# A change to a kernel

A Trainium2 kernel in raw Bass. Each change is traced through the code before it is run; then its result is given, and at the end why.

## The inputs

From the reference program:

~~~python
D_MODEL = 1024
BATCH = 1
SEQ = 2048
DEPTH = 2
GRID_W = 64
CTX_LEN = 256
N_MIXERS = 2
N_A = (DEPTH + 1) // 2
N_B = DEPTH // 2
N_HEADS = 8
NOPE_DIM = 128
ROPE_DIM = 64
V_DIM = 128
Q_LORA = 384
KV_LORA = 256
ATTN_W = N_HEADS * V_DIM
MLA_IN = Q_LORA + KV_LORA + ROPE_DIM + ATTN_W
ROPE_BASE = 10000.0
Q_BLOCK = 128
CONV_W = D_MODEL
CONV_K = 31
CONV_PAD = CONV_K // 2
EPS = 1e-6
kernel_name = "hybrid_mla_conformer_prefix_dit"
_drawn_inputs = setup_inputs
def setup_inputs(seed: int = 0) -> dict:
    key = jax.random.key(seed)
    ks = iter(jax.random.split(key, 32))
    f32 = jnp.float32
    def nrm(shape, scale):
        return jax.random.normal(next(ks), shape, f32) * scale
    d = D_MODEL
    return {
        "x": nrm((BATCH, SEQ, d), 1.0),
        "c": nrm((BATCH, d), 1.0),
        "ctx": nrm((BATCH, CTX_LEN, d), 1.0),
        "c_ctx": nrm((d,), 1.0),
        "w_mod": nrm((DEPTH, d, 3 * d), 0.3 * d ** -0.5),
        "b_mod": nrm((DEPTH, 3 * d), 0.01),
        "g_pre": 1.0 + nrm((DEPTH, d), 0.02),
        "g_post": 1.0 + nrm((DEPTH, d), 0.02),
        "mla_w_in": nrm((N_A, d, MLA_IN), d ** -0.5),
        "mla_g_q": 1.0 + nrm((N_A, Q_LORA), 0.02),
        "mla_w_uq": nrm((N_A, Q_LORA, N_HEADS * (NOPE_DIM + ROPE_DIM)), Q_LORA ** -0.5),
        "mla_g_kv": 1.0 + nrm((N_A, KV_LORA), 0.02),
        "mla_w_ukv": nrm((N_A, KV_LORA, N_HEADS * (NOPE_DIM + V_DIM)), KV_LORA ** -0.5),
        "mla_w_o": nrm((N_A, ATTN_W, d), ATTN_W ** -0.5),
        "cv_w_in": nrm((N_B, d, 3 * CONV_W), d ** -0.5),
        "cv_w_dw": nrm((N_B, CONV_K, 1, CONV_W), CONV_K ** -0.5),
        "cv_b_dw": nrm((N_B, CONV_W), 0.01),
        "cv_g_ln": 1.0 + nrm((N_B, CONV_W), 0.02),
        "cv_b_ln": nrm((N_B, CONV_W), 0.01),
        "cv_w_o": nrm((N_B, CONV_W, d), CONV_W ** -0.5),
    }
def setup_inputs(seed=0):
    import zlib
    import numpy as np
    out = dict(_drawn_inputs(seed))
    spreads = {}
    factors = {'ctx': 5.01,
     'c_ctx': 3.106,
     'b_mod': 3.262,
     'g_pre': 8.0,
     'g_post': 8.0,
     'mla_g_q': 8.0,
     'mla_g_kv': 8.0,
     'cv_b_dw': 46.778,
     'cv_g_ln': 35.909,
     'cv_b_ln': 64.0}
    for name, (base, spread) in spreads.items():
        noise = np.random.default_rng([zlib.crc32(name.encode()), seed]).standard_normal(out[name].shape)
        drawn = base * np.exp(spread * noise) if base else spread * noise
        out[name] = __import__('jax').numpy.asarray(drawn.astype(out[name].dtype))
    for name, factor in factors.items():
        out[name] = (out[name] * factor).astype(out[name].dtype)
    return out
~~~

## The kernel

This version passes the check below. Parts that the changes do not touch are left out, as marked.

~~~python
import itertools
from contextlib import ExitStack
import numpy as np
import concourse.bass as bass
from concourse import mybir
F32 = mybir.dt.float32
F32R = mybir.dt.float32r
ALU = mybir.AluOpType
ACT = mybir.ActivationFunctionType
AXX = mybir.AxisListType.X
P = 128
D = 1024
KD = D // P
# ... lines 14 to 16 left out
NBLK = SEQ // BLK
HEADS, NOPE, ROPE, VDIM = 8, 128, 64, 128
QL, KVL = 384, 256
KQ, KKV = QL // P, KVL // P
# ... lines 21 to 23 left out
NCOL = SEQ // PHASES
# ... lines 25 to 29 left out
NCHUNK = 5
MOD_TILES = 2 * 3 * KD
MOD_FIRST = 2 * KD
# ... lines 33 to 37 left out
    def __init__(self, eng, sem, base=0):
        self.eng, self.sem, self.base, self.n = eng, sem, base, 0
# ... lines 40 to 43 left out
class Net:
    def __init__(self, nc, stack):
        self.nc, self.stack = nc, stack
    def sem(self, name):
        return self.nc.alloc_semaphore(name=name)
    def sems(self, name, n):
        return [self.sem(f"{name}{i}") for i in range(n)]
# ... lines 51 to 54 left out
def placed(nc, name, shape, dtype, at):
    with ExitStack() as st:
        if at:
            st.enter_context(nc.sbuf_tensor("to_" + name, [P, at // 4], F32))
        return st.enter_context(nc.sbuf_tensor(name, shape, dtype))
def load_first(nc, net, sp, pieces):
    for x in pieces:
# ... lines 62 to 66 left out
        else:
            rows = slice((x - 2 * NCHUNK - 1) * ROPE, (x - 2 * NCHUNK) * ROPE)
# ... lines 69 to 98 left out
def heads_high(nc, net, act, p):
    act.wait_ge(net.s_o[p % 2], 16 * (p // 2 + 1))
    nc.scalar.activation(net.o_hi[:, p % 2], net.o_raw[:, p % 2], ACT.Copy).then_inc(net.s_ohi, 1)
# ... lines 102 to 105 left out
def w_o0_high(nc, net, act, k):
    act.wait_ge(net.s_w0[k], 16)
    nc.scalar.activation(net.w0hi[:, k], net.w0raw[:, k], ACT.Copy).then_inc(net.s_w0hi, 1)
# ... lines 109 to 113 left out
    return nc.scalar.activation(out, sums, ACT.Sqrt, scale=1.0 / n, bias=net.eps[:])
def split3(nc, out, whi, wlo, xhi, xlo, first, last):
    nc.tensor.matmul(out, whi, xhi, start=first, stop=False)
    nc.tensor.matmul(out, whi, xlo, start=False, stop=False)
    return nc.tensor.matmul(out, wlo, xhi, start=False, stop=last)
def scale_rows(nc, net, l, streams):
    scale = 3 * KD * l + KD
# ... lines 121 to 132 left out
def front(nc, net):
    R = BLK // P
    MR = 7
# ... lines 136 to 165 left out
    with nc.cleanup_on_exit(), ExitStack() as st:
        sb = lambda n, s, d=F32: st.enter_context(nc.sbuf_tensor("fr_" + n, s, d))
        h1hi, h1lo = (sb(n, [P, KD, BLK], F32R) for n in ("h1hi", "h1lo"))
        tmp = sb("tmp", [P, 2, BLK])
        wst = sb("w", [P, 2, D])
        whi, wlo = sb("whi", [P, 3, D], F32R), sb("wlo", [P, 3, D], F32R)
        lat = sb("lat", [P, MR * D])
        rs = sb("rs", [P, 2, BLK])
# ... lines 174 to 193 stand in the diff
        ps = st.enter_context(nc.psum_tensor("fr_ps", [P, 4, BLK], F32))
        T = st.enter_context(nc.psum_tensor("fr_T", [P, 2, BLK], F32))
# ... lines 196 to 205 stand in the diff
        block = st.enter_context(nc.Block())
        SMALL = 4 * 16
# ... lines 208 to 224 stand in the diff
            return 2 * KQ * P if name[0] == "U" else D
        def norm_of(t, which):
            return 2 * t + (which == "q") if which != "c" else 2 * NBLK
        def parts(which):
            return {"kv": (KQ, KKV, BLK), "q": (0, KQ, BLK), "c": (KQ, KKV, CTX)}[which]
        def done_parts(t, which):
# ... lines 231 to 236 stand in the diff
                src, row, tiles, _ = hid[b]
                for r in range(tiles):
                    sp.dma_start(xt[:, r], src[row + r * P:row + (r + 1) * P, :]).then_inc(s_x[r], 16)
            def load_w(g):
                name = seq[g][1]
# ... lines 242 to 255 stand in the diff
                t, name = seq[g]
                cols = slice(t * BLK, (t + 1) * BLK)
                for o, (kind, i, e, w, ctx) in enumerate(outs[g], first_out[g]):
                    if kind in ("R", "C"):
# ... lines 260 to 263 left out
                    if kind == "rope":
                        u = roped[o] + t + 1
                        sp.wait_ge(s_rope, u + 1)
                        sp.dma_start(net.qr[i, :, cols], rob[:, u % 2]).then_inc(s_rst[u % 2], 16)
# ... lines 268 to 270 left out
                    to = slice(SEQ, TOK) if ctx else cols
                    if kind == "val":
                        dst = net.v[(NKT - CTX // P if ctx else t * R) + i, :, e * BLK:(e + 1) * BLK]
# ... lines 274 to 276 left out
                if name == "G0":
                    u = 5 * t
                    sp.wait_ge(s_rope, u + 1)
                    sp.dma_start(net.kr[:, cols], rob[:, u % 2]).then_inc(s_rst[u % 2], 16)
            for g, (t, name) in enumerate(seq):
# ... lines 282 to 287 stand in the diff
                    for i in range(2):
                        sp.dma_start(cs[:, i], net.rope_tab[i, :, t * BLK:(t + 1) * BLK]).then_inc(s_cs, 16)
                    if t == 0:
                        sp.wait_ge(s_T, KD)
                        load_x(1)
                if name == "U0" and t + 2 < len(hid):
                    sp.wait_ge(s_T, (t + 2) * KD)
# ... lines 295 to 312 left out
        def _(pe):
            def transposes(b, k):
                _, _, tiles, _ = hid[b]
                n = b * KD + k
                if k == 0:
                    pe.wait_ge(s_xv, sum(len(by_vector(x)) for x in range(b + 1)))
                    pe.wait_ge(s_xg, sum(hid[x][2] - len(by_vector(x)) for x in range(b + 1)))
                if n >= 2:
                    pe.wait_ge(s_h, n - 1)
                for r in range(tiles):
                    mm = nc.tensor.transpose(T[:, n % 2, r * P:(r + 1) * P], xt[:, r, k * P:(k + 1) * P], net.ident[:])
                mm.then_inc(s_T, 1)
            def column_sum(t, which):
                n = norm_of(t, which)
                w = parts(which)[2]
                pe.wait_ge(s_ssum, n + 1)
# ... lines 329 to 354 stand in the diff
                if name[0] in "KVU":
                    pe.wait_ge(s_xlo, 5 * t + (5 if name[0] == "U" else KKV))
                for o, (kind, i, e, w, ctx) in enumerate(outs[g], first_out[g]):
# ... lines 358 to 361 left out
                    out = ps[:, o % 4, 0:w]
                    if kind in ("R", "G", "C"):
                        hb = 0 if ctx else hs
# ... lines 365 to 372 stand in the diff
                            mm = split3(nc, out, whi[:, ws, c], wlo[:, ws, c], hhi[hb][:, k, 0:w], hlo[hb][:, k, 0:w],
                                        k == 0, k == KD - 1)
                    elif kind == "val":
                        n = slice(i * P, (i + 1) * P)
                        for k in range(KKV):
                            c = slice(k * BLK, (k + 1) * BLK)
                            a, b = (chi[:, k, n], clo[:, k, n]) if ctx else (xhi[:, KV0 + k, n], xlo[:, KV0 + k, n])
                            mm = split3(nc, out, a, b, whi[:, ws, c], wlo[:, ws, c], k == 0, k == KKV - 1)
                    else:
                        kc, x0 = (KKV, KV0) if kind == "key" else (KQ, 0)
                        for k in range(kc):
                            c = slice((e * kc + k) * P, (e * kc + k + 1) * P)
                            a, b = (chi[:, k], clo[:, k]) if ctx else (xhi[:, x0 + k], xlo[:, x0 + k])
                            mm = split3(nc, out, whi[:, ws, c], wlo[:, ws, c], a, b, k == 0, k == kc - 1)
                    mm.then_inc(s_out, 1)
# ... lines 388 to 400 left out
        def _(act):
            def statistics(b, first=0, last=R):
                for r in range(first, min(last, hid[b][2])):
                    act.wait_ge(s_x[r], 16 * sum(r < h[2] for h in hid[:b + 1]))
                    if b or r:
                        act.wait_ge(s_ss, first_tile[b] + r)
                        act.wait_ge(s_hlo, b * KD)
                    nc.scalar.activation(junk[:], xt[:, r], ACT.Square, accum_out=sx[:, r:r + 1]).then_inc(s_ss, 1)
            def statistics_root(b):
                act.wait_ge(s_ss, first_tile[b + 1])
                if b:
                    act.wait_ge(s_xv, sum(len(by_vector(x)) for x in range(b)))
                    act.wait_ge(s_xg, sum(hid[x][2] - len(by_vector(x)) for x in range(b)))
                n = hid[b][2]
                root_mean(nc, net, rx[:, 0:n], sx[:, 0:n], D).then_inc(s_rt, 1)
            def w_high(g):
# ... lines 417 to 420 left out
                nc.scalar.activation(whi[:, g % 3, 0:n], w_slot(g)[:, 0:n], ACT.Copy).then_inc(s_whi, 1)
            def modulated(b, k):
# ... lines 423 to 428 stand in the diff
                                     scale=amul[:, 0, k, s:s + 1], bias=mod[:, k, s:s + 1]).then_inc(s_h, 1)
            def square(t, which):
# ... lines 431 to 441 left out
            def root(t, which):
# ... lines 443 to 446 left out
                root_mean(nc, net, rs[:, n % 2, 0:w], SUM[:, n % 2, 0:w], kc * P).then_inc(s_root, 1)
            def latent_high(t, which):
# ... lines 449 to 451 left out
                    act.wait_ge(s_out, first_out[start_of[t]])
                for k in range(kc):
# ... lines 454 to 464 stand in the diff
                    w_high(1)
# ... lines 466 to 471 stand in the diff
                if t < LAST:
                    if name == "R4":
                        statistics(t + 1, 0, 2)
                    if name == "R5":
                        statistics(t + 1, 2, R)
# ... lines 477 to 510 left out
                for o, (kind, i, e, w, ctx) in enumerate(outs[g], first_out[g]):
# ... lines 512 to 514 left out
                    if kind == "R":
# ... lines 516 to 519 left out
                        dst, func = raw[:, i], ACT.Copy
                    elif kind == "C":
                        dst, func = rawc[:, i - KQ], ACT.Copy
                    else:
                        b = ob_of[o]
                        if b >= 4:
# ... lines 526 to 531 stand in the diff
        def _(dve):
            def inverse(b):
# ... lines 534 to 542 stand in the diff
                nc.vector.tensor_tensor(wlo[:, g % 3, 0:n], w_slot(g)[:, 0:n], whi[:, g % 3, 0:n].bitcast(F32),
                                        ALU.subtract).then_inc(s_wlo, 1)
            def split_hidden(b, k):
                _, _, tiles, _ = hid[b]
                n, w = b * KD + k, tiles * P
                hi, lo = (t[b % 2][:, k, 0:w] for t in (hhi, hlo))
# ... lines 549 to 555 stand in the diff
                n, (x0, kc, w) = norm_of(t, which), parts(which)
                dve.wait_ge(s_sq, n + 1)
                if n:
                    dve.wait_ge(s_sum, n)
                add = nc.vector.tensor_tensor(ssum[:, 0:w], xn[:, x0, 0:w], xn[:, x0 + 1, 0:w], ALU.add)
                if kc == 3:
                    add.then_inc(s_ones, 1)
                    dve.wait_ge(s_ones, t + 1)
                    add = nc.vector.tensor_tensor(ssum[:, 0:w], ssum[:, 0:w], xn[:, x0 + 2, 0:w], ALU.add)
                add.then_inc(s_ssum, 1)
# ... lines 566 to 569 left out
            def latent_norm(t, which):
# ... lines 571 to 573 left out
                for k in range(kc):
                    src = rawc[:, k] if which == "c" else raw[:, x0 + k]
                    nc.vector.scalar_tensor_tensor(out=xn[:, x0 + k, 0:w], in0=src, scalar=gain[:, k:k + 1],
                                                   in1=rs[:, n % 2, 0:w], op0=ALU.mult, op1=ALU.mult).then_inc(s_xn, 1)
            def latent_low(t, which):
                x0, kc, w = parts(which)
                d = done_parts(t, which)
                for k in range(kc):
                    dve.wait_ge(s_xhi, d + k + 1)
                    hi, lo = (chi[:, k], clo[:, k]) if which == "c" else (xhi[:, x0 + k], xlo[:, x0 + k])
                    nc.vector.tensor_tensor(lo, xn[:, x0 + k, 0:w], hi.bitcast(F32), ALU.subtract).then_inc(s_xlo, 1)
            def rotate(u, src, read):
# ... lines 586 to 589 left out
                nc.vector.stream_shuffle(t2[:], src, SHUFFLE).then_inc(s_rob, 1)
                nc.vector.tensor_tensor(rob[:, u % 2], src, cs[:, 0], ALU.mult).then_inc(read, 1)
                dve.wait_ge(s_rob, 2 * u + 1)
# ... lines 593 to 617 stand in the diff
                    split_hidden(0, k)
            w_low(1)
            dve.wait_ge(s_gains, 64)
            for g, (t, name) in enumerate(seq):
                if g + 2 < NG:
                    w_low(g + 2)
                if t < LAST:
                    p = ORDER.index(name) - 1
                    if p >= 0 and ORDER[p] in T_AFTER:
# ... lines 627 to 662 left out
                    first_low(nc, net, dve, FIRST_AT.index(name))
                for o, (kind, i, e, w, ctx) in enumerate(outs[g], first_out[g]):
# ... lines 665 to 670 stand in the diff
                if b == 0:
                    continue
                pool.wait_ge(s_rx, b + 1)
                for r in range(1, tiles, 2):
                    normalise(nc.gpsimd, r).then_inc(s_xg, 1)
def attention(nc, net):
# ... lines 677 to 682 left out
    with nc.cleanup_on_exit(), ExitStack() as st:
        sb = lambda n, s, d=F32: st.enter_context(nc.sbuf_tensor("at_" + n, s, d))
# ... lines 685 to 698 left out
        ones = sb("ones", [P, P], F32R)
# ... lines 700 to 707 left out
        T = st.enter_context(nc.psum_tensor("at_T", [P, 2, BLK], F32))
# ... lines 709 to 714 left out
        s_g = net.sems("at_g_in", 2)
        s_ogst = net.s_ogst
        s_wmod = net.sems("at_wmod_in", 2)
        s_mused, s_mprod, s_mstep, s_mod, s_amul, s_gp, s_gpT, s_row = (
            net.sem("at_" + n) for n in ("mod_used", "mod_prod", "mod_step", "mod", "amul", "gp", "gpt", "row"))
        s_k = net.sem("at_k_in")
        s_kr, s_khi, s_klo, s_qhi, s_qlo = net.s_kr, net.s_khi, net.s_klo, net.s_qhi, net.s_qlo
        (s_v, s_vhi, s_vlo, s_qk, s_mx, s_nmax, s_exp, s_rl, s_dg, s_tr, s_hi, s_lo, s_mm, s_gden, s_og, s_recip, s_dghi,
         s_ones, s_dgx) = (net.sem("at_" + n) for n in (
# ... lines 724 to 813 left out
        def _(pe):
# ... lines 815 to 833 left out
            def transposes(h, j, n):
                b = index(h, j)
                m = n + SLOTS * j
                if not (isinstance(h, int) and h == 0 and m < 2):
                    prev = (n - 2) % SLOTS
                    if slots[prev] == "den":
                        pe.wait_ge(s_hi, h * (SLOTS * NBH) + (m - 1))
                    else:
                        before = sum(1 for x in range(n - 1 if n >= 2 else SLOTS + n - 1) if slots[x] != "den")
                        pe.wait_ge(s_lo, (b if n >= 2 else b - 1) * NKT + before)
                if opening(h, j) and n == 1:
                    pe.wait_ge(s_exp, (QT - 1) * NCHUNK + 2)
                out = T[:, m % 2]
                kt = slots[n]
                if kt == "den":
                    pe.wait_ge(s_dg, b * QT + QT)
                    nc.tensor.matmul(out, ones[:], dghi[:, j % 2], start=True, stop=False)
                    mm = nc.tensor.matmul(out, ones[:], dglo[:, j % 2], start=False, stop=True)
                else:
                    if kt % (BLK // P) == 0:
                        pe.wait_ge(s_exp, b * (QT * NCHUNK) + ((QT - 1) * NCHUNK + kt // (BLK // P) + 1))
                    for i in range(QT):
                        mm = nc.tensor.transpose(out[:, i * P:(i + 1) * P], prob[:, j % 2, i, kt * P:(kt + 1) * P],
                                                 net.ident[:])
                mm.then_inc(s_tr, 1)
# ... lines 859 to 924 left out
        def _(act):
# ... lines 926 to 944 left out
            def exponential(h, j, i, c):
# ... lines 946 to 954 left out
                nc.scalar.activation(prob[:, j % 2, i, k], bank(h, j, i, c)[:, 0:k.stop - k.start], ACT.Exp, scale=SCALE,
                                     bias=nmax[:, i % 2:i % 2 + 1],
                                     accum_out=lsum[:, i % 2, c:c + 1]).then_inc(s_exp, 1)
# ... lines 958 to 1206 left out
def attn_out(nc, net):
    W = 256
    TB = W // P
    NT = SEQ // P
    R = BLK // P
    W_HIGH, W_LOW = 7, 4
    with nc.cleanup_on_exit(), ExitStack() as st:
        sb = lambda n, s, at: placed(nc, "ao_" + n, s, F32, at)
        whi, wlo, ohi, olo = net.w0hi, net.w0lo, net.o_hi, net.o_lo
        hb, ob = sb("hb", [P, 4, BLK], 49152), sb("ob", [P, 2, D], 57344)
        gp, tmp = sb("gp", [P, D], 65536), sb("tmp", [P, D], 69632)
        xt, junk = sb("x", [P, 4, D], 73728), sb("junk", [P, D], 124928)
        ss, rr, sx, rx = (sb(n, [P, NT], 90112 + 4 * NT * i) for i, n in enumerate(("ss", "rr", "sx", "rx")))
        xn = sb("xn", [P, 2 * R, D], 161792)
        hlast = net.h1raw[:, HOMES[NBLK - 1]]
        ps = st.enter_context(nc.psum_tensor("ao_ps", [P, 3, D], F32))
        T = st.enter_context(nc.psum_tensor("ao_T", [P, 2, BLK], F32))
        s_x, s_st, s_hst = net.sems("ao_x_in", 4), net.sems("ao_stored", 2), net.sems("ao_h_stored", 4)
        s_wlo, s_olo = net.s_w0lo, net.s_olo
# ... lines 1226 to 1229 left out
        mod, amul = net.mod, net.amul
# ... lines 1231 to 1332 left out
            def normalise(n):
                dve.wait_ge(s_rtx, n + 1)
                nc.vector.reciprocal(rx[:, n:n + 1], rx[:, n:n + 1]).then_inc(s_rx, 1)
                dve.wait_ge(s_rx, n + 1)
                if n >= 2 * R:
                    dve.wait_ge(s_T, (n // R - 1) * KD)
                nc.vector.tensor_scalar(xn[:, n % (2 * R)], ob[:, n % 2], rx[:, n:n + 1], None, ALU.mult).then_inc(s_xn, 1)
# ... lines 1340 to 1354 left out
            def transposes(t, k):
                n = t * KD + k
                pe.wait_ge(s_xn, (t + 1) * R - (t == L))
                if n >= 2:
                    pe.wait_ge(s_h, n - 1)
                for r in range(width(t) // P):
                    mm = nc.tensor.transpose(T[:, n % 2, r * P:(r + 1) * P],
                                             xn[:, t % 2 * R + r, k * P:(k + 1) * P], net.ident[:])
                mm.then_inc(s_T, 1)
# ... lines 1364 to 1388 left out
def conv_in(nc, net, hhi, hlo, z0, zs, qs):
    GROUPS = D // P
    CH = P // CCH
    with nc.cleanup_on_exit(), ExitStack() as st:
        sb = lambda n, s, d=F32: st.enter_context(nc.sbuf_tensor("ci_" + n, s, d))
# ... lines 1394 to 1396 left out
        whi, wlo = sb("whi", [P, 3, D], F32R), sb("wlo", [P, 3, D], F32R)
# ... lines 1398 to 1409 left out
        ps = st.enter_context(nc.psum_tensor("ci_ps", [P, 8, BLK], F32))
# ... lines 1411 to 1417 left out
        s_h = net.sems("ci_h_in", 2 * (NBLK - 1))
        s_hhi, s_hlo = net.sem("ci_hhi"), net.sem("ci_hlo")
# ... lines 1420 to 1703 left out
        def _(pe):
            def product(g, s, bank, b):
                for k in range(KD):
                    if isinstance(g, int) and g == 0 and s == B:
                        pe.wait_ge(s_hlo, (b + 1) % NBLK * KD + k + 1)
                    mm = split3(nc, ps[:, bank], whi[:, s, k * P:(k + 1) * P], wlo[:, s, k * P:(k + 1) * P],
                                hhi[:, home(b), k], hlo[:, home(b), k], k == 0, k == KD - 1)
                return mm
            def convolve(g, q):
# ... lines 1713 to 1717 left out
                for j in range(OFFS):
                    w = [t[:, q % 2, j].rearrange("p c f -> p (c f)") for t in (bhi, blo)]
                    mm = split3(nc, ps[:, 6 + q % 2, 0:NCOL], w[0], w[1], uhi[:, q % 2, j:j + NCOL],
# ... lines 1721 to 1771 left out
def conv_out(nc, net, z0, zs, qs):
# ... lines 1773 to 1778 left out
    with nc.cleanup_on_exit(), ExitStack() as st:
        sb = lambda n, s, d=F32: st.enter_context(nc.sbuf_tensor("co_" + n, s, d))
        wlo, whi = (sb(n, [P, KD, D], F32R) for n in ("wlo", "whi"))
        z, gt = sb("z", [P, 2, KD, W]), sb("gt", [P, 2, KD, W])
        vhi, vlo = sb("vhi", [P, 2, KD, W], F32R), sb("vlo", [P, 2, KD, W], F32R)
        sb("sums", [P, 3 * NCOL])
# ... lines 1785 to 1792 left out
        xt = sb("x", [P, 2, D])
        gp, tmp, junk = sb("gp", [P, D]), sb("tmp", [P, D]), sb("junk", [P, D])
        ob = sb("ob", [P, 2, D])
        ss, rr = sb("ss", [P, 2]), sb("rr", [P, 2])
        ps = st.enter_context(nc.psum_tensor("co_ps", [P, 2, D], F32))
# ... lines 1798 to 1816 left out
        def rows(dram, b, u):
# ... lines 1818 to 1840 left out
        def _(act):
# ... lines 1842 to 1847 left out
            def swish(b, only=None):
                if b:
                    act.wait_ge(s_vlo, before(b))
                for i, ks in enumerate(parts(b)):
# ... lines 1852 to 1854 left out
                    for k in range(ks.start, ks.stop):
                        nc.scalar.activation(v[:, k], z[:, b % 2, k], ACT.Silu,
                                             scale=gln[:, k:k + 1], bias=bln[:, k:k + 1]).then_inc(s_v, 1)
# ... lines 1858 to 1903 left out
        def _(dve):
# ... lines 1905 to 1911 left out
            def normalise(b):
                dve.wait_ge(s_rt, b + 1)
                nc.vector.reciprocal(rs[:, b % 2], rs[:, b % 2]).then_inc(s_rs, 1)
                dve.wait_ge(s_rs, b + 1)
                for i, k in enumerate(parts(b)):
                    dve.wait_ge(s_zc, before(b) + (i + 1))
                    nc.vector.tensor_tensor(z[:, b % 2, k], z[:, b % 2, k],
                                            rs[:, b % 2].unsqueeze(1).to_broadcast([P, k.stop - k.start, W]),
                                            ALU.mult).then_inc(s_zn, 1)
# ... lines 1921 to 1947 left out
            def gate_and_low_first():
                dve.wait_ge(s_gt[0], 32)
                ks = parts(0)
                for i in range(len(ks) + 1):
                    if i < len(ks):
                        dve.wait_ge(s_v, ks[i].stop)
                        nc.vector.tensor_tensor(v[:, ks[i]], v[:, ks[i]], gt[:, 0, ks[i]], ALU.mult).then_inc(s_vg, 1)
# ... lines 1955 to 1959 left out
            nc.vector.tensor_copy(same[:], phase[:].unsqueeze(1).to_broadcast([P, CCH, PHASES])).then_inc(s_same, 1)
            nc.vector.scalar_tensor_tensor(out=m[:], in0=zs[:], scalar=1.0 / EACH, in1=z0[:], op0=ALU.mult,
                                           op1=ALU.add).then_inc(s_m, 1)
            nc.vector.tensor_tensor(dev[:], zs[:], zs[:], ALU.mult).then_inc(s_dev, 1)
            dve.wait_ge(s_dev, 1)
            nc.vector.scalar_tensor_tensor(out=m2[:], in0=dev[:], scalar=-1.0 / EACH, in1=qs[:], op0=ALU.mult,
                                           op1=ALU.add).then_inc(s_m2, 1)
            nc.vector.tensor_copy(pick[:], phase[:].unsqueeze(2).to_broadcast([P, PHASES, P])).then_inc(s_same, 1)
# ... lines 1968 to 1970 left out
            nc.vector.scalar_tensor_tensor(out=dev[:], in0=pall[:, 0:W], scalar=-1.0 / PARTS, in1=m[:], op0=ALU.mult,
                                           op1=ALU.add).then_inc(s_dev, 1)
            dve.wait_ge(s_dev, 2)
            nc.vector.tensor_tensor(dev[:], dev[:], dev[:], ALU.mult).then_inc(s_dev, 1)
            dve.wait_ge(s_dev, 3)
            nc.vector.scalar_tensor_tensor(out=m2[:], in0=dev[:], scalar=float(EACH), in1=m2[:], op0=ALU.mult,
                                           op1=ALU.add).then_inc(s_m2, 1)
# ... lines 1978 to 1994 left out
        def _(pe):
            def statistics(b):
                if b:
                    pe.wait_ge(s_rt, b)
# ... lines 1999 to 2008 left out
            for b in range(NB):
                for u in range(TB):
# ... lines 2011 to 2014 left out
                    for h in range(2):
                        c = slice(h * BLK, (h + 1) * BLK)
                        for k in range(KD):
# ... lines 2018 to 2021 left out
                            if n == 0 and h == 0:
                                pe.wait_ge(s_wlo, k + 1)
                            mm = split3(nc, ps[:, u, c], vhi[:, b % 2, k, tok], vlo[:, b % 2, k, tok],
                                        whi[:, k, c], wlo[:, k, c], k == 0, k == KD - 1)
                        if u == 1 and h == 0 and b + 2 < NB:
                            statistics(b + 2)
                    mm.then_inc(s_y, 1)
def build(nc, io, out):
    with ExitStack() as stack:
        net = Net(nc, stack)
        sb = lambda n, s, d=F32: stack.enter_context(nc.sbuf_tensor(n, s, d))
# ... lines 2033 to 2039 stand in the diff
        net.gate0 = scratch("silu_gate0", [HEADS, P, SEQ])
        net.qn = scratch("q_nope", [HEADS, P, SEQ])
        net.qr = scratch("q_rope", [HEADS // 2, P, SEQ])
        net.qr_heads = net.qr.rearrange("t (e p) n -> (t e) p n", e=2)
        net.kn = scratch("k_nope", [HEADS, P, TOK])
        net.kr = scratch("k_rope", [P, TOK])
        net.v = scratch("values", [NKT, P, HEADS * VDIM])
        net.og = scratch("attn_gated", [HEADS, P, SEQ])
        net.x1 = scratch("x1", [SEQ, D])
        net.h1 = scratch("h1", [KD, P, SEQ])
        net.u_phases = scratch("u_phases", [KD, P, PHASES, NCOL])
        net.u_chunks = net.u_phases.rearrange("g (q c) s n -> (g q) (c s) n", c=CCH)
        net.z_phases = scratch("z_phases", [KD, P, PHASES, NCOL])
        net.z_chunks = net.z_phases.rearrange("g (q c) s n -> (g q) (c s) n", c=CCH)
        net.gate1 = scratch("silu_gate1", [KD, P, PHASES, NCOL])
        net.gp_row = scratch("gate_rows", [2 * KD, P])
        net.gp_flat = net.gp_row.rearrange("(l k) p -> l (k p)", l=2)
        net.ident, net.ones = sb("ident", [P, P]), sb("ones", [P, P])
        net.eps = sb("eps", [P, 1])
        net.phase = sb("phase", [P, PHASES])
        net.s_wo1 = net.sems("w_o1_in", KD)
        net.s_cw = net.sems("cv_w_in", 3)
        net.s_w0, net.s_o = net.sems("w_o0_in", KD), net.sems("og_in", 2)
        net.s_w0hi, net.s_w0lo, net.s_ohi, net.s_olo = (net.sem(n) for n in ("w_o0_high", "w_o0_low", "og_high", "og_low"))
        net.s_st = net.sems("fr_stored", 4)
        net.s_q = net.sems("q_in", 2)
        net.s_k1, net.s_krin, net.s_krhi, net.s_kr, net.s_khi, net.s_klo, net.s_qhi, net.s_qlo = (net.sem(n) for n in (
            "first_k_in", "kr_in", "kr_high", "kr_low", "k_high", "k_low", "q_high", "q_low"))
        net.s_ogst, net.s_rowst = net.sems("og_stored", 2), net.sem("rows_stored")
        net.mod = sb("mod", [P, 6 * KD, 2])
        net.amul = sb("amul", [P, 2, KD, 2])
        net.cc = sb("c_silu", [P, KD, 2])
        net.bm = sb("b_mod", [P, MOD_TILES])
        net.gpre, net.gpost = sb("g_pre", [P, 2, KD]), sb("g_post", [P, 2, KD])
        held = NBLK * KD * BLK * 4
        net.w0hi, net.w0lo, net.w0raw = (placed(nc, n, [P, KD, D], d, at) for n, d, at in (
            ("w_o0_hi", F32R, 0), ("w_o0_lo", F32R, 92160), ("w_o0_raw", F32, 92160)))
        net.o_hi, net.o_lo, net.o_raw = (placed(nc, n, [P, 2, KD, NCOL], d, at) for n, d, at in (
# ... lines 2078 to 2084 stand in the diff
            placed(nc, n, [P, 2, BLK], d, FIRST_HOME + 16 * TOK + 8 * BLK * i) for i, (n, d) in enumerate((
                ("at_qst", F32), ("at_qrst", F32), ("at_qhi", F32R), ("at_qlo", F32R), ("at_qr", F32R))))
        net.h1raw = placed(nc, "h1raw", [P, NBLK, KD, BLK], F32, 0)
        net.cw = placed(nc, "cv_w", [P, 3, D], F32, CW_HOME)
        net.w1raw = placed(nc, "w_o1_raw", [P, KD, D], F32, 0)
        hlo, hhi = (placed(nc, n, [P, NBLK, KD, BLK], F32R, at) for n, at in (("h1lo", 0), ("h1hi", held)))
        z0, zs, qs = (placed(nc, n, [P, NCOL], F32, 2 * held + i * 4 * NCOL)
                      for i, n in enumerate(("z_first", "z_sum", "z_square_sum")))
# ... lines 2093 to 2097 left out
def constants():
# ... lines 2099 to 2105 left out
    for a in range(2):
        for h in range(2):
            rows = slice(a * half + h * half // 2, a * half + (h + 1) * half // 2)
            tab[0, rows, :SEQ], tab[1, rows, :SEQ] = np.cos(ang[a]), (2 * h - 1) * np.sin(ang[a])
    mask = (np.arange(P)[:, None] // PHASES == np.arange(CCH)[None, :]).astype(np.float32)
    phase = (np.arange(P)[:, None] % PHASES == np.arange(PHASES)[None, :]).astype(np.float32)
    return {"rope_tab": np.tile(tab, (1, 2, 1)), "mask": mask, "phase": phase, "ident": np.eye(P, dtype=np.float32)}
def layout(i):
    a = {k: np.asarray(v) for k, v in i.items()}
    tiles = lambda w: w.reshape(w.shape[0] // P, P, -1, P).transpose(2, 1, 0, 3)
    cols = lambda w: w.reshape(-1, P).T
    out = {"x": a["x"][0], "ctx": a["ctx"][0]}
    out["c_cols"] = np.stack([cols(a["c"][0]), cols(a["c_ctx"])], axis=2)
# ... lines 2119 to 2124 stand in the diff
    w = np.concatenate([w[:, :rope0], w[:, rope0:rope0 + ROPE], w[:, rope0:rope0 + ROPE], w[:, rope0 + ROPE:]], axis=1)
    front_w = np.zeros((len(CHUNKS), P, D), np.float32)
    front_w[:len(RAWS + GATES)] = tiles(w).reshape(-1, P, D)
    w = a["mla_w_uq"][0].reshape(QL, HEADS, NOPE + ROPE)
    w = np.concatenate([w[:, :, NOPE:].reshape(QL, -1), w[:, :, :NOPE].reshape(QL, -1)], axis=1)
    w = tiles(w).reshape(len(QS), 2, P, QL).transpose(0, 2, 1, 3).reshape(len(QS), P, 2 * QL)
    front_w[CHUNKS.index("U0"):CHUNKS.index("K0"), :, :2 * QL] = w
    w = a["mla_w_ukv"][0].reshape(KVL, HEADS, NOPE + VDIM)
    keys = tiles(w[:, :, :NOPE].reshape(KVL, -1)).reshape(len(KEYS), 4, P, KVL)
    front_w[CHUNKS.index("K0"):CHUNKS.index("V0")] = keys.transpose(0, 2, 1, 3).reshape(len(KEYS), P, D)
# ... lines 2135 to 2153 left out
def kernel(**inputs):
# ... lines 2155 to 2158 left out
    io = {k: nc.dram_tensor(f"in_{k}", v.shape, F32, kind="ExternalInput").ap() for k, v in arrays.items()}
# ... lines 2160 to 2163 left out
~~~

## The check

Each version is built for the chip and then run in the instruction-level simulator with its race detector on. The run must end, and the outputs must be finite and agree with the reference within bounds. A version can fail by a data race, a semaphore race, a deadlock, NaN or inf, wrong values, a read of memory that it has not written, or a refusal by the build. The simulator fills memory that was never written with NaN and refuses most reads of bytes that still belong to an earlier tile.

## Change 1, to the kernel above

~~~diff
--- before.py
+++ after.py
@@ -174,20 +174,21 @@
         ob = sb("ob", [P, 4, BLK])
         xt = sb("x", [P, R, D])
         h0hi, h0lo = (sb(n, [P, KD, BLK], F32R) for n in ("h0hi", "h0lo"))
-        wmod2 = sb("w_mod", [P, 2, KD, P])
+        wmod2 = sb("w_mod", [P, 2, D])
         hhi, hlo = (h0hi, h1hi), (h0lo, h1lo)
         raw = lat[:, 0:6 * BLK].rearrange("p (m n) -> p m n", m=6)
         xn = lat[:, 6 * BLK:11 * BLK].rearrange("p (m n) -> p m n", m=5)
         ssum = lat[:, 11 * BLK:12 * BLK]
-        wmod1 = lat.rearrange("p (r k c) -> p r k c", r=MR, k=KD)
+        wmod1 = lat.rearrange("p (r n) -> p r n", r=MR)
         rawc = sb("rawc", [P, 3, CTX])
         xhi, xlo = sb("xhi", [P, 5, BLK], F32R), sb("xlo", [P, 5, BLK], F32R)
+        cond = [wmod2[:, 1], placed(nc, "fr_cond", [P, D], F32, 0)]
         chi, clo = sb("chi", [P, KKV, CTX], F32R), sb("clo", [P, KKV, CTX], F32R)
         cs = sb("cs", [P, 2, BLK])
         t2 = sb("t2", [P, BLK])
         rob = sb("rob", [P, 2, BLK])
-        mrow = rob[0:2]
         junk = tmp.rearrange("p a n -> p (a n)")
+        msum = sb("msum", [P, MOD_FIRST, 2])
         sx, rx = sb("sx", [P, R]), sb("rx", [P, R])
         gq, gkv = sb("gq", [P, KQ]), sb("gkv", [P, KKV])
         wst2 = sb("w2", [P, D])
@@ -196,10 +197,11 @@
         SUM = st.enter_context(nc.psum_tensor("fr_sum", [P, 2, BLK], F32))
         s_mw, s_w, s_x = net.sems("fr_mod_in", MOD_FIRST), net.sems("fr_w_in", 3), net.sems("fr_x_in", R)
         s_st, s_rst = net.s_st, net.sems("fr_rstored", 2)
-        (s_small, s_gains, s_csilu, s_mdot, s_mrow, s_mturn, s_mod, s_amul, s_ones, s_whi, s_wlo, s_ss, s_rt, s_rx, s_xv, s_xg, s_T, s_h,
+        s_c, s_again = net.sems("fr_c_in", 2), net.sems("fr_mod_again", 2)
+        (s_small, s_gains, s_csilu, s_mdot, s_mod, s_amul, s_ones, s_whi, s_wlo, s_ss, s_rt, s_rx, s_xv, s_xg, s_T, s_h,
          s_hhi, s_hlo, s_out, s_eva, s_evd, s_sq, s_ssum, s_sum, s_root, s_rinv, s_xn, s_xhi, s_xlo, s_cs, s_rob,
          s_rope, s_kr, s_krot, s_const) = (net.sem("fr_" + n) for n in (
-             "small", "gains", "csilu", "mod_dot", "mod_row", "mod_turn", "mod", "amul", "ones", "whi", "wlo", "ss", "rt", "rx", "xv", "xg", "T",
+             "small", "gains", "csilu", "mod_dot", "mod", "amul", "ones", "whi", "wlo", "ss", "rt", "rx", "xv", "xg", "T",
              "h", "hhi", "hlo", "out", "eva", "evd", "sq", "ssum", "sum", "root", "rinv", "xn", "xhi", "xlo", "cs_in",
              "rob", "rope", "kr_stored", "kr_read", "const"))
         mod, amul, cc = net.mod, net.amul, net.cc
@@ -208,17 +210,13 @@
         KV0 = KQ
         MG = 4
         PAIR = KD // MG
+        dot_at = {start_of[1] + 3 * i: i for i in range(MOD_FIRST)}
+        def mod_weights(i):
+            return net.mod_raw[:, i] if i < KD else wmod1[:, i - KD] if i < KD + MR else wmod2[:, 0]
+        def mod_group(m):
+            return [base + m * PAIR + e for base in (0, KD) for e in range(PAIR)]
         def by_vector(b):
             return range(0, hid[b][2], 2 if b else 1)
-        def mod_weights(i):
-            return net.mod_raw[:, i] if i < KD else wmod1[:, i - KD] if i < KD + MR else wmod2[:, i - KD - MR]
-        def mod_group(m):
-            return [base + m * PAIR + e for base in (0, KD) for e in range(PAIR)]
-        def mod_rows(m):
-            return (SUM[:, m] if m < 2 else ps[:, m])[0:2]
-        def mod_sums(m):
-            n = 4 * PAIR
-            return ps[:, 1, m * n:(m + 1) * n].rearrange("p (a s) -> p a s", s=2)
         def w_slot(g):
             return wst2 if g % 3 == 2 else wst[:, g % 3]
         def width_of(name):
@@ -231,6 +229,7 @@
             return 5 * t + (KKV if which == "q" else 0) if which != "c" else 5 * NBLK
         @block.sync
         def _(sp):
+            sp.dma_start(cond[0], net.c_rows[0:1, :].to_broadcast([P, D])).then_inc(s_c[0], 16)
             for dst, src in ((cc, net.c_cols), (net.bm, net.b_mod), (net.gpre, net.g_pre), (net.ident, net.ident_in)):
                 sp.dma_start(dst[:], src).then_inc(s_small, 16)
             def load_x(b):
@@ -242,14 +241,18 @@
                 c = CHUNKS.index(name if name[0] != "C" else "R" + name[1])
                 n = width_of(name)
                 sp.dma_start(w_slot(g)[:, 0:n], net.w_front[c, :, 0:n]).then_inc(s_w[g % 3], 16)
+            def load_mod_again(i):
+                sp.wait_ge(s_mdot, MOD_FIRST + max(0, i - 1))
+                sp.dma_start(wmod2[:, i % 2], net.w_modr[i]).then_inc(s_again[i % 2], 16)
             load_x(0)
             for m in range(MG):
                 for i in mod_group(m):
-                    sp.dma_start(mod_weights(i), net.w_mod[i]).then_inc(s_mw[i], 16)
+                    sp.dma_start(mod_weights(i), net.w_modr[i]).then_inc(s_mw[i], 16)
                 if m == 0:
                     load_w(0)
             load_w(1)
             load_w(2)
+            sp.dma_start(cond[1][:], net.c_rows[1:2, :].to_broadcast([P, D])).then_inc(s_c[1], 16)
             for dst, src in ((net.gpost, net.g_post), (net.phase, net.phase_in), (gq, net.g_q), (gkv, net.g_kv)):
                 sp.dma_start(dst[:], src).then_inc(s_gains, 16)
             def stores(g):
@@ -282,6 +285,11 @@
                 if g + 3 < NG:
                     sp.wait_ge(s_wlo, g + 1)
                     load_w(g + 3)
+                if t == 0 and name == "G7":
+                    for i in range(2):
+                        load_mod_again(i)
+                if g in dot_at and 0 < dot_at[g] < MOD_FIRST - 1:
+                    load_mod_again(dot_at[g] + 1)
                 if name == "R3":
                     if t:
                         sp.wait_ge(s_rope, 5 * t)
@@ -329,26 +337,10 @@
                 if n >= 2:
                     pe.wait_ge(s_root, n - 1)
                 nc.tensor.matmul(SUM[:, n % 2, 0:w], net.ones[:], ssum[:, 0:w], start=True, stop=True).then_inc(s_sum, 1)
-            def modulation(m):
-                rows, sums = mod_rows(m), mod_sums(m)
-                for a, i in enumerate(mod_group(m)):
-                    pe.wait_ge(s_mw[i], 16)
-                    for k in range(KD):
-                        mm = nc.tensor.matmul(rows[:, a * P:(a + 1) * P], cc[:, k], mod_weights(i)[:, k], start=k == 0,
-                                              stop=k == KD - 1)
-                mm.then_inc(s_mdot, 1)
-                for k in range(m * PAIR, (m + 1) * PAIR):
-                    transposes(0, k)
-                pe.wait_ge(s_mrow, m + 1)
-                for a in range(2 * PAIR):
-                    mm = nc.tensor.matmul(sums[:, a], mrow[:, m % 2, a * P:(a + 1) * P], net.ident[0:2, 0:2], start=True,
-                                          stop=True)
-                mm.then_inc(s_mturn, 1)
             pe.wait_ge(s_small, SMALL)
             pe.wait_ge(s_const, 2)
-            pe.wait_ge(s_csilu, 1)
-            modulation(0)
-            modulation(1)
+            for k in range(PAIR):
+                transposes(0, k)
             for g, (t, name) in enumerate(seq):
                 hs, ws = t % 2, g % 3
                 pe.wait_ge(s_wlo, g + 1)
@@ -365,8 +357,9 @@
                         for k in range(KD):
                             if ctx and i == 3:
                                 pe.wait_ge(s_hlo, NBLK * KD + k + 1)
-                            if g == 0 and k in (PAIR, 2 * PAIR):
-                                modulation(k // PAIR + 1)
+                            if g == 0 and k % PAIR == 0 and k < KD - PAIR:
+                                for e in range(PAIR):
+                                    transposes(0, k + PAIR + e)
                             if kind == "R" and i == 3:
                                 pe.wait_ge(s_hlo, t * KD + k + 1)
                             c = slice(k * P, (k + 1) * P)
@@ -423,6 +416,8 @@
                 _, _, tiles, s = hid[b]
                 n = b * KD + k
                 act.wait_ge(s_T, n + 1)
+                if s and k == 0:
+                    act.wait_ge(s_amul, MG + 1)
                 if n >= 2:
                     act.wait_ge(s_hlo, n - 1)
                 nc.scalar.activation(tmp[:, n % 2, 0:tiles * P], T[:, n % 2, 0:tiles * P], ACT.Identity,
@@ -454,11 +449,16 @@
                     act.wait_ge(s_xn, d + k + 1)
                     dst = chi[:, k] if which == "c" else xhi[:, x0 + k]
                     nc.scalar.activation(dst, xn[:, x0 + k, 0:w], ACT.Copy).then_inc(s_xhi, 1)
+            act.wait_ge(s_c[0], 16)
+            nc.scalar.activation(cond[0], cond[0], ACT.Silu).then_inc(s_csilu, 1)
             act.wait_ge(s_small, SMALL)
             nc.scalar.activation(cc[:], cc[:], ACT.Silu).then_inc(s_csilu, 1)
             act.wait_ge(s_const, 2)
             statistics(0)
             statistics_root(0)
+            act.wait_ge(s_rx, 1)
+            for r in range(R):
+                nc.scalar.activation(xt[:, r], xt[:, r], ACT.Copy, scale=rx[:, r:r + 1]).then_inc(s_xv, 1)
             w_high(0)
             for k in range(KD):
                 if k == KD - PAIR:
@@ -466,6 +466,9 @@
                 if k % PAIR == 0:
                     act.wait_ge(s_amul, k // PAIR + 1)
                 modulated(0, k)
+                if k < KD - PAIR:
+                    act.wait_ge(s_h, k + 1)
+                    nc.scalar.activation(hhi[0][:, k], tmp[:, k % 2], ACT.Copy).then_inc(s_hhi, 1)
             for g, (t, name) in enumerate(seq):
                 if g + 2 < NG:
                     w_high(g + 2)
@@ -526,6 +529,9 @@
                             act.wait_ge(s_st[b % 4], 16 * (b // 4))
                         dst, func = ob[:, b % 4, 0:w], ACT.Silu if kind == "G" else ACT.Copy
                     nc.scalar.activation(dst, ps[:, o % 4, 0:w], func).then_inc(s_eva, 1)
+                if t == 0 and name == "G0":
+                    act.wait_ge(s_c[1], 16)
+                    nc.scalar.activation(cond[1][:], cond[1][:], ACT.Silu).then_inc(s_csilu, 1)
         def normalise(eng, r):
             return eng.tensor_scalar(xt[:, r], xt[:, r], rx[:, r:r + 1], None, ALU.mult)
         @block.vector
@@ -534,9 +540,10 @@
                 dve.wait_ge(s_rt, b + 1)
                 r = rx[:, 0:hid[b][2]]
                 nc.vector.reciprocal(r, r).then_inc(s_rx, 1)
-                dve.wait_ge(s_rx, b + 1)
-                for r in by_vector(b):
-                    normalise(nc.vector, r).then_inc(s_xv, 1)
+                if b:
+                    dve.wait_ge(s_rx, b + 1)
+                    for r in by_vector(b):
+                        normalise(nc.vector, r).then_inc(s_xv, 1)
             def w_low(g):
                 n = width_of(seq[g][1])
                 dve.wait_ge(s_whi, g + 1)
@@ -549,7 +556,8 @@
                 dve.wait_ge(s_h, n + 1)
                 if b >= 2 and k == 0:
                     dve.wait_ge(s_out, first_out[start_of[b - 1]])
-                nc.vector.tensor_copy(hi, tmp[:, n % 2, 0:w]).then_inc(s_hhi, 1)
+                if n >= KD - PAIR:
+                    nc.vector.tensor_copy(hi, tmp[:, n % 2, 0:w]).then_inc(s_hhi, 1)
                 dve.wait_ge(s_hhi, n + 1)
                 nc.vector.tensor_tensor(lo, tmp[:, n % 2, 0:w], hi.bitcast(F32), ALU.subtract).then_inc(s_hlo, 1)
             def square_sum(t, which):
@@ -593,25 +601,28 @@
                 nc.vector.tensor_tensor(t2[:], t2[:], cs[:, 1], ALU.mult).then_inc(s_rob, 1)
                 dve.wait_ge(s_rob, 2 * u + 2)
                 nc.vector.tensor_tensor(rob[:, u % 2], rob[:, u % 2], t2[:], ALU.add).then_inc(s_rope, 1)
-            def modulation_group(m):
-                dve.wait_ge(s_mdot, m + 1)
-                nc.vector.tensor_copy(mrow[:, m % 2], mod_rows(m)).then_inc(s_mrow, 1)
-                dve.wait_ge(s_mturn, m + 1)
-                for part in range(2):
-                    i = slice(part * KD + m * PAIR, part * KD + (m + 1) * PAIR)
-                    nc.vector.tensor_tensor(mod[:, i], mod_sums(m)[:, part * PAIR:(part + 1) * PAIR],
-                                            net.bm[:, i].unsqueeze(2).to_broadcast([P, PAIR, 2]), ALU.add).then_inc(s_mod, 1)
-                dve.wait_ge(s_mod, 2 * (m + 1))
-                k = slice(m * PAIR, (m + 1) * PAIR)
-                nc.vector.scalar_tensor_tensor(out=amul[:, 0, k], in0=mod[:, KD + m * PAIR:KD + (m + 1) * PAIR], scalar=1.0,
-                                               in1=net.gpre[:, 0, k].unsqueeze(2).to_broadcast([P, PAIR, 2]),
-                                               op0=ALU.add, op1=ALU.mult).then_inc(s_amul, 1)
+            def dot(i, s, w):
+                nc.vector.scalar_tensor_tensor(out=w, in0=w, scalar=1.0, in1=cond[s][:, 0:D], op0=ALU.mult, op1=ALU.mult,
+                                               accum_out=msum[:, i, s:s + 1]).then_inc(s_mdot, 1)
+            def modulation(s, k, n):
+                part = lambda a: a.rearrange("p (a k) -> p a k", a=2)[:, :, k]
+                nc.vector.tensor_tensor(part(mod[:, 0:MOD_FIRST, s]), part(msum[:, :, s]), part(net.bm[:, 0:MOD_FIRST]),
+                                        ALU.add).then_inc(s_mod, 1)
+                dve.wait_ge(s_mod, n)
+                nc.vector.scalar_tensor_tensor(out=amul[:, 0, k, s], in0=part(mod[:, 0:MOD_FIRST, s])[:, 1], scalar=1.0,
+                                               in1=net.gpre[:, 0, k], op0=ALU.add, op1=ALU.mult).then_inc(s_amul, 1)
             nc.vector.memset(net.eps[:], EPS).then_inc(s_const, 1)
             nc.vector.memset(net.ones[:], 1.0).then_inc(s_const, 1)
+            dve.wait_ge(s_csilu, 1)
             dve.wait_ge(s_small, SMALL)
-            inverse(0)
             for m in range(MG):
-                modulation_group(m)
+                for e, i in enumerate(mod_group(m)):
+                    dve.wait_ge(s_mw[i], 16)
+                    dot(i, 0, mod_weights(i))
+                    if m == e == 0:
+                        inverse(0)
+                dve.wait_ge(s_mdot, 2 * PAIR * (m + 1))
+                modulation(0, slice(m * PAIR, (m + 1) * PAIR), m + 1)
                 if m == 0:
                     w_low(0)
                 for k in range(m * PAIR, (m + 1) * PAIR):
@@ -665,6 +676,14 @@
                     if by_dve[o]:
                         dve.wait_ge(s_out, o + 1)
                         rotate(roped[o] + t + 1, ps[:, o % 4], s_evd)
+                if g in dot_at:
+                    i = dot_at[g]
+                    dve.wait_ge(s_csilu, 3)
+                    dve.wait_ge(s_again[i % 2], 16 * (i // 2 + 1))
+                    dot(i, 1, wmod2[:, i % 2])
+                    if i == MOD_FIRST - 1:
+                        dve.wait_ge(s_mdot, 2 * MOD_FIRST)
+                        modulation(1, slice(0, KD), MG + 1)
         @block.gpsimd
         def _(pool):
             for b, (_, _, tiles, _) in enumerate(hid):
@@ -2033,7 +2052,8 @@
         scratch = lambda n, s: nc.dram_tensor(n, s, F32, kind="Internal").ap()
         net.x, net.ctx, net.c_cols, net.out = io["x"], io["ctx"], io["c_cols"], out
         net.w_mod, net.b_mod, net.g_pre, net.g_post = io["w_mod"], io["b_mod"], io["g_pre"], io["g_post"]
-        net.w_front, net.g_q, net.g_kv = (io[n] for n in ("w_front", "g_q", "g_kv"))
+        net.c_rows, net.w_modr, net.w_front, net.g_q, net.g_kv = (
+            io[n] for n in ("c_rows", "w_modr", "w_front", "g_q", "g_kv"))
         net.w_o0, net.cv_w_in, net.taps, net.b_dw = io["w_o0"], io["cv_w_in"], io["taps"], io["b_dw"]
         net.g_ln, net.b_ln, net.w_o1 = io["g_ln"], io["b_ln"], io["w_o1"]
         net.ident_in, net.mask_in, net.phase_in, net.rope_tab = (io[n] for n in ("ident", "mask", "phase", "rope_tab"))
@@ -2078,7 +2098,7 @@
             ("og_hi", F32R, 129024), ("og_lo", F32R, 145408), ("og_raw", F32, 145408)))
         net.khi, net.klo, net.krhi, net.krlo = (placed(nc, n, [P, TOK], F32R, FIRST_HOME + 4 * TOK * i)
                                                 for i, n in enumerate(("at_khi", "at_klo", "at_krhi", "at_krlo")))
-        net.mod_raw = placed(nc, "w_mod_raw", [P, KD, KD, P], F32, 0)
+        net.mod_raw = placed(nc, "w_mod_raw", [P, KD, D], F32, 0)
         net.k_raw, net.kr_raw = (placed(nc, n, [P, TOK], F32, FIRST_HOME + 4 * TOK * i)
                                  for i, n in ((1, "k_raw"), (3, "kr_raw")))
         net.qst, net.qrst, net.qhi, net.qlo, net.qr_hl = (
@@ -2119,6 +2139,8 @@
     out["w_mod"] = np.concatenate([tiles(a["w_mod"][l]) for l in range(2)])
     out["b_mod"] = cols(a["b_mod"].reshape(-1))
     out["g_pre"], out["g_post"] = (a[n].reshape(2, KD, P).transpose(2, 0, 1) for n in ("g_pre", "g_post"))
+    out["c_rows"] = np.stack([a["c"][0], a["c_ctx"]])
+    out["w_modr"] = a["w_mod"][0][:, :MOD_FIRST * P].T.reshape(MOD_FIRST, P, D)
     out["g_q"], out["g_kv"] = cols(a["mla_g_q"][0]), cols(a["mla_g_kv"][0])
     w = a["mla_w_in"][0]
     rope0 = QL + KVL
~~~

### Trace

1. Hunks in order.
- 174: `wmod2` becomes [P,2,D]; `cond` is `wmod2[:, 1]` plus a `placed` tensor at 0; `mrow` goes; `msum` [P,16,2] arrives.
- 196: semaphores `s_c`, `s_again` in; `s_mrow`, `s_mturn` out.
- 208: `dot_at`, new `mod_weights`.
- SP: `c_rows` loads, `w_modr` loads, `load_mod_again`.
- PE: `modulation` removed, bare `transposes` kept.
- ACT: Silu on `cond`, scaling of block 0's `xt`, hi copies for k<6, a wait on `s_amul`.
- DVE: `dot`, `modulation(s, k, n)`, `inverse(0)` shortened, second-pass dots.
- build/layout: `c_rows`, `w_modr`, `mod_raw` [P,KD,D].

2. Where does `cond[1]` lie? `placed(..., 0)` adds no filler, allocates at the current stack top and frees. The next tensors are `chi` and `clo`, 2 x 256 x 4 = 2048 bytes each, so the 4096 bytes of `cond[1]` are exactly theirs. Its DMA fills it, ACT waits `s_c[1]` 16 and applies Silu, and DVE waits `s_csilu` 3, so bytes are written before read. `chi` is written by `latent_high("c")` from context latents. These follow `modulated` with s=1, which waits `s_amul` MG+1 = 5, raised after all 32 dots. The overlay is closed.

3. Slots of `wmod2`. First pass: i<8 in `mod_raw`, 8..14 in `lat`, 15 in `wmod2[:, 0]`; slot 1 holds `cond[0]`. `load_mod_again(0)` and `(1)` both wait `s_mdot` 16, when all first-pass dots have ended, so overwriting `cond[0]` is ordered. i=2 waits 17 (second-pass dot 0 done, slot 0 free); i=8 waits 23; i=15 waits 30, that is dot 13 done, same slot. Loads 0,1 go out at G7, 2..15 at dot positions 1..14: all sixteen. DVE waits `s_again[i % 2]` at 16*(i//2+1): 16 for i=0, 128 for i=15. One transfer is in flight per semaphore.

4. Does SP block on something it must itself feed? At g = 24+3i it loads i+1 and waits for dot i-1, which DVE runs at g-3. DVE there needs weights for g-1, which SP loaded at g-4. The bytes of dot i-1 were loaded at g-4 or earlier. No cycle in the printed order; the placement of `stores(g)` in the loop is left out.

5. Range of `dot_at`. Chunks per block are 6 R, 8 G, 6 U, 2 K, 2 V = 24, so positions run 24..69, inside blocks 1 and 2. Could ACT stop on `s_amul` 5 before DVE reaches 69? For the context b=4, `split_hidden` at k=0 waits `first_out[start_of[3]]`, all outputs of block 2, so context hidden work belongs to block 3. The exact ACT call is in left-out lines.

6. `mod_raw` and `lat` aliases. `mod_raw` is 32 KiB at base 0, over `h1hi` and `h1lo`. Dots now write it in place on DVE; `h1` is written by DVE after waits on `s_mdot` 16. `lat` becomes `raw`, written by ACT only after its wait on `s_amul` 4, which follows `s_mdot` 16. The removed PE reads need no successor wait.

7. Dots and `modulation`. Group m=0 is [0,1,8,9], m=3 is [6,7,14,15]; waits on `s_mdot` are 4, 8, 12, 16, then 32. `part` views sixteen as [2,8], taking [P,2,2] or [P,2,8]; `bm` and `gpre` slices match. `s_mod` 1..4 and then 5 gate the `amul` read. `w_modr` tile i row p is the weight column i*128+p, matching `cond` along D. Both tensor inputs start at partition 0, so the quadrant rule for two SBUF inputs in the Trainium skill's VectorE page is met. The summing by `accum_out` on this instruction is what the code relies on; the Trainium skill says only that such ops write out an accumulator.

8. `modulation(1, ...)` writes column 1 of `mod` and `amul`, and ACT reads column 0 for block 3. Do they share bytes? The elements are `[..., 0:1]` and `[..., 1]`, four bytes each, interleaved and disjoint. Were the two not ordered, only a detector working on whole spans would object.

9. Block 0 normalisation. ACT: `statistics_root(0)` waits for the squares, DVE's reciprocal raises `s_rx` to 1, ACT waits and scales R=4 tiles, raising `s_xv` to 4. PE at k=0 waits 4, and 0 on `s_xg`. DVE reaches `inverse(0)` after one dot, which needs `s_csilu` 1 (raised at the head of ACT) and a DMA. Later `statistics_root(1)` waits `s_xv` 4, so DVE's increments for b=1 come after ACT's.

10. Pipeline start on PE. Transposes 0,1 precede the loop; at g=0, k=0,2,4 issue 2-3, 4-5, 6-7. Transpose 2 waits `s_h` 1, from `modulated(0,0)`, which needs `s_T` 1 and `s_amul` 1. PE's `s_wlo` 1 needs `w_high(0)`, before the ACT loop, and `w_low(0)`, after group 0: both free of PE. `modulated(0,2)` waits `s_hlo` 1, from DVE `split_hidden(0,0)`, waiting `s_hhi` 1 from ACT's copy directly after `modulated(0,0)`. Matmul k waits `s_hlo` k+1 with its transposes issued two ahead. The chain ends at k=7.

11. `s_hhi` has two incrementers: ACT for n=0..5, DVE for n>=6. DVE waited `s_hhi` 6 at n=5, so the order is fixed. ACT waits `s_h` k+1 before reading `tmp`, and overwriting waits `s_hlo` n-1, which implies that copy finished.

12. Space. The listed front tensors make 205 KiB = 209920; small front tensors 52 plus `msum` 128; persistent 1956 with PHASES 8 (16384 bytes of `og_raw` give NCOL 256). Sum 212056, against about 212,800: about 700 spare. `msum` follows `rob`, so `xt`, `h0` and `wmod2` keep their offsets.

13. Operands. ACT Copy with a [P,1] scale is within the affine input that the Trainium skill's ScalarE page describes. The `c_rows` broadcast is a repeated DMA source, which the DMA page allows.

14. No fault is met. The riskiest new access is the reuse of `wmod2[:, 1]` over `cond[0]`, closed by `sp.wait_ge(s_mdot, MOD_FIRST + max(0, i - 1))`; next is `cond[1]` under `chi`/`clo`, closed by `act.wait_ge(s_amul, MG + 1)`. The forecast is a pass, with residual doubt over left-out ACT ordering and interleaved columns.

Verdict before the run: it passes the check (chance of passing: 79 in 100).

### Result

The version passed the check. It also gave the right result on a Trainium2 chip.

## Why change 1 passed

A near version deadlocked:

~~~text
DeadlockException: Deadlock detected!
simulate(): machine quiescent with 48 timeline(s) still parked — deadlock:
  core 0 I-3677: parked on SemWait { wait: SyncWait { sync_type: semaphore, id: 189, ant_name: Some("fr_out"), wait_mode: sem_ge_imm, wait_value: Some(3), wait_reg: None }, receive_overhead_ns: 8 }
  core 0 I-4799: parked on SemWait { wait: SyncWait { sync_type: semaphore, id: 173, ant_name: Some("fr_csilu"), wait_mode: sem_ge_imm, wait_value: Some(3), wait_reg: None }, receive_overhead_ns: 11 }
[cut]
~~~

From that version to this one:

~~~diff
--- before.py
+++ after.py
@@ -630,5 +630,4 @@
             w_low(1)
             dve.wait_ge(s_gains, 64)
-            dve.wait_ge(s_csilu, 3)
             for g, (t, name) in enumerate(seq):
                 if g + 2 < NG:
@@ -680,4 +679,5 @@
                 if g in dot_at:
                     i = dot_at[g]
+                    dve.wait_ge(s_csilu, 3)
                     dve.wait_ge(s_again[i % 2], 16 * (i // 2 + 1))
                     dot(i, 1, wmod2[:, i % 2])
~~~

The easiest place to break is where DVE waits for the Silu of `cond[1]`. ACT raises `s_csilu` to 3 only inside its loop, behind `if t == 0 and name == "G0":`, after the output copies of that chunk. To get there ACT needs outputs from PE, and PE opens each chunk with `pe.wait_ge(s_wlo, g + 1)`. DVE supplies `w_low(0)` and `w_low(1)` before its loop and `w_low(2)` only at g = 0 inside it.

The near version placed `dve.wait_ge(s_csilu, 3)` before that loop. `s_wlo` then stops at 2, so PE can finish g = 0 and 1 but not g = 2. The message shows I-4799 parked on `fr_csilu` 3, likely DVE, and I-3677 parked on `fr_out` 3, likely ACT wanting the third output. PE's own entry is not among the printed lines; its wait on `s_wlo` 3 is likely.

Here the wait stands under `if g in dot_at:`, first met at g = 24, the start of block 1. By then DVE has issued its work for every chunk of block 0 and `w_low` up to g = 26, so nothing ACT needs to reach G0 lies behind the wait. The rule comes from the code: an engine's wait must not precede, on its own queue, work that the awaited increment depends on.

The trace in hindsight. The forecast was right. The order steps 4, 10 and 11 decided it, but none put the decisive question: step 2 used "DVE waits `s_csilu` 3" only to show that bytes are written before they are read, never asking whether ACT can raise 3 while DVE stands there. Step 4 tested SP's waits and step 5 ACT's wait on `s_amul`. Step 14 named other accesses as riskiest.

The pass settles the doubt of step 7 over `accum_out` in the simulator; the chip's right result supports it there. Step 4 left `stores(g)` open, and step 5 the ACT call, both on left-out lines; the pass shows no deadlock from either.

To carry over. When a change adds a wait for an increment that another engine makes inside its loop, list what that engine needs to reach the increment, and check that the waiting engine issues all of it before the wait.
